# A change to a kernel

A Trainium2 kernel in Tile. Each change is traced through the code before it is run; then its result is given, and at the end why.

## The inputs

From the reference program:

~~~python
D_MODEL = 1024
BATCH = 1
SEQ = 512
DEPTH = 2
GRID_W = 64
CTX_LEN = 256
N_EVEN = (DEPTH + 1) // 2
N_ODD = DEPTH // 2
HEAD_DIM = 64
ATTN_HEADS = (D_MODEL // 2) // HEAD_DIM
ATTN_KV_HEADS = ATTN_HEADS // 4
ATTN_GROUP = ATTN_HEADS // ATTN_KV_HEADS
WINDOW = 128
ATTN_BLOCK = 128
ROPE_BASE = 10000.0
HGRN_EXPAND = 128
HGRN_WIDTH = D_MODEL // 2
HGRN_HEADS = HGRN_WIDTH // HGRN_EXPAND
HGRN_DK = HGRN_EXPAND
HGRN_DV = HGRN_EXPAND
CHUNK = 64
RET_HEADS = 4
RET_DK = D_MODEL // RET_HEADS
RET_DV = 2 * RET_DK
RET_BASE = 10000.0
FFN_HIDDEN = -(-8 * D_MODEL // (3 * 256)) * 256
A_Q = ATTN_HEADS * HEAD_DIM
A_KV = ATTN_KV_HEADS * HEAD_DIM
EVEN_PARTS = (('a_q', A_Q), ('a_k', A_KV), ('a_v', A_KV), ('b_q', HGRN_WIDTH), ('b_ff', HGRN_WIDTH),
              ('b_fb', HGRN_WIDTH), ('b_i', HGRN_WIDTH), ('b_g', HGRN_WIDTH))
EVEN_IN = A_Q + 2 * A_KV + 5 * HGRN_WIDTH
EVEN_OUT = A_Q + HGRN_HEADS * HGRN_DV
ODD_OUT = RET_HEADS * RET_DV
EPS = 1e-6
def setup_inputs(seed=0):
    out = dict(first_inputs(seed))
    for name, value in second_inputs(seed + 1).items():
        if name != "x":
            out[name + "_2"] = value
    return out
def setup_inputs(seed=0):
    import zlib
    import numpy as np
    out = dict(_drawn_inputs(seed))
    spreads = {}
    factors = {'norm_g': 3.002,
     'attn_qk_norm_g': 8.0,
     'attn_sink': 8.0,
     'hgrn_out_norm_g': 8.0,
     'hgrn_lb': 8.0,
     'conv_dw_b_2': 11.458,
     'conv_ln_b_2': 20.404,
     'diff_lambda_k2_2': 11.322,
     'post_mix_w_2': 4.056,
     'pre_mlp_w_2': 3.759,
     'post_mlp_w_2': 4.194,
     'conv_ln_w_2': 7.074,
     'diff_lambda_k1_2': 3.797,
     'diff_subln_w_2': 5.852,
     'delta_norm_w_2': 8.0}
    for name, (base, spread) in spreads.items():
        noise = np.random.default_rng([zlib.crc32(name.encode()), seed]).standard_normal(out[name].shape)
        drawn = base * np.exp(spread * noise) if base else spread * noise
        out[name] = jnp.asarray(drawn.astype(out[name].dtype))
    for name, factor in factors.items():
        out[name] = (out[name] * factor).astype(out[name].dtype)
    return out
~~~

## The kernel

This version passes the check below. Parts that the changes do not touch are left out, as marked.

~~~python
import math
from contextlib import ExitStack
import numpy as np
import concourse.bass as bass
import concourse.tile as tile
from concourse import mybir
F32 = mybir.dt.float32
F32R = mybir.dt.float32r
U32 = mybir.dt.uint32
I32 = mybir.dt.int32
AF = mybir.ActivationFunctionType
ALU = mybir.AluOpType
# ... lines 13 to 20 left out
def shape_constants():
# ... lines 22 to 25 left out
    same = ch[:, None] == ch[None, :]
    s, t = i[:, None], i[None, :]
    n6 = np.arange(64)
    r_, t_ = n6[:, None], n6[None, :]
    def boundary(size):
        b0 = t_ // size * size + size // 2
        qpos = (t_ >= b0)
        return np.where(qpos, (r_ >= b0) & (r_ <= t_), (r_ > t_) & (r_ < b0)) * 1.0
    m0 = t_ // 16 * 16 + 8
    mid = np.where(t_ >= m0, ((r_ >= m0) & (r_ <= t_)) * 1.0, ((r_ > t_) & (r_ < m0)) * -1.0)
    var = [(r_ <= t_) * 1.0, boundary(64), boundary(32), mid]
    tail = (r_ > t_) * 1.0
    gq = np.zeros((P, 2, 4, P))
    gk = np.zeros((P, 2, P))
    for cc in range(2):
        q = slice(64 * cc, 64 * cc + 64)
        for v in range(4):
            gq[q, 0, v, q] = var[v]
            gq[q, 1, v, q] = var[v][::-1, ::-1]
        gk[q, 0, q] = tail
        gk[q, 1, q] = tail[::-1, ::-1]
    gm = np.zeros((P, 2, 3, P))
    for v, w in enumerate((64, 32, 16)):
        blk = (i // w)[:, None] == (i // w)[None, :]
        if v < 2:
            hs, ht = (s % w) >= w // 2, (t % w) >= w // 2
            gm[:, 0, v] = blk & ~hs & ht
            gm[:, 1, v] = blk & hs & ~ht
        else:
            gm[:, 0, v] = blk & (s <= t)
            gm[:, 1, v] = blk & (s >= t)
    c["gq"], c["gk"], c["gm"] = gq.reshape(P, 1024), gk.reshape(P, 256), gm.reshape(P, 768)
    tok = np.arange(SEQ)
    inv = 10000.0 ** (-np.arange(16) / 16)
    ang = np.concatenate([(tok // 64)[:, None] * inv, (tok % 64)[:, None] * inv], -1)
    rp = np.zeros((SEQ, 2, 64))
    rp[:, 0, :32] = np.cos(ang)
    rp[:, 0, 32:] = np.cos(ang)
    rp[:, 1, :32] = -np.sin(ang)
    rp[:, 1, 32:] = np.sin(ang)
    c["rope"] = rp.reshape(4, P, 128).transpose(1, 0, 2)
    sl = np.zeros((P, 2))
    sl[:, 0] = i % 32 == 0
    sl[:, 1] = i % 32 == 1
    c["sel"] = sl
    wm = np.zeros((P, 384))
    wm[:, 0:128] = np.where(t >= s, 0.0, -1e30)
    wm[:, 256:384] = np.where(t <= s, 0.0, -1e30)
    c["winmask"] = wm
    same64 = (i // 64)[:, None] == (i // 64)[None, :]
    dm = np.zeros((P, 6, P))
    dm[:, 0] = same64 * (s <= t)
    dm[:, 1] = same64 * (s >= t)
    dm[:, 2] = same64 * (s > t)
    dm[:, 3] = same64 * (s < t)
    dm[:, 4, 0] = i < 64
    dm[:, 4, 1] = i >= 64
    dm[:, 5] = same64
    c["dm"] = dm.reshape(P, 768)
    n64 = np.arange(64)[None, :]
    dc = np.zeros((P, 3, 64))
    dc[:, 0] = i[:, None] % 64 <= n64
    dc[:, 1] = i[:, None] % 64 >= n64
    dc[:, 2] = i[:, None] % 64 == n64
    c["dmc"] = dc.reshape(P, 192)
    c["eye32"] = np.tile(np.eye(32).reshape(1, 1024), (64, 1))
    c["half"] = np.stack([i % 64 < 32, i % 64 >= 32], 1)
    c["dist"] = -np.abs(np.arange(896)[None, :] - 384 - i[:, None])
    theta = 1.0 / (10000.0 ** np.linspace(0.0, 1.0, 128))
    ang = theta[:, None] * tok[None, :]
    c["rrope"] = np.stack([np.cos(ang), np.sin(ang)], 1)
    lg = np.log(1.0 - 2.0 ** (-5.0 - np.arange(4)))
    rl = np.zeros((4, P, 896))
    rc = np.zeros((4, P, 640))
    for h in range(4):
        f, b = lg[h], lg[3 - h]
        dt = np.arange(896)[None, :] - 384 - i[:, None]
        rl[h] = np.where(dt >= 0, np.exp(f * np.maximum(dt, 0)), 0) + np.where(dt <= 0, np.exp(b * np.maximum(-dt, 0)), 0)
        dt = np.arange(640)[None, :] - 128 - i[:, None]
        rc[h] = np.exp(f * (256 + dt)) + np.exp(b * (512 - dt))
    c["ret"] = np.concatenate([rl, rc], 2) / 16.0
    return {k: np.ascontiguousarray(v, dtype=np.float32) for k, v in c.items()}
BAL = ((0, 0, 0), (0, 0, 0), (0, 0, 0))
SOL = ("dve", "dve", "pool")
class Kern:
    def __init__(self, tc, I, out, tap=None):
        self.tc, self.nc, self.I, self.out = tc, tc.nc, I, out
        self._tap = tap
        self.load = {"act": 0.0, "dve": 0.0, "pool": 0.0}
        self.np = 0
        self.pd = self.px = None
    def level(self, act, dve, pool):
        self.load = {"act": 1e3 * act, "dve": 1e3 * dve, "pool": 1e3 * pool}
    def tap(self, name, ap):
        if self._tap is not None and name in self._tap:
            self.nc.sync.dma_start(self._tap[name], ap)
    def pick(self, **opts):
        e = min(opts, key=lambda k: self.load[k] + opts[k])
        self.load[e] += opts[e]
        return e
    def split(self, hi, lo, src, n, psum=False):
        nc = self.nc
        if psum:
            e = self.pick(act=60 + 0.83 * n, dve=70 + 1.04 * n)
        else:
            e = self.pick(act=90 + 0.85 * n, dve=70 + 0.52 * n, pool=160 + 0.83 * n)
        if e == "act":
            nc.scalar.copy(hi, src)
        elif e == "dve":
            nc.vector.tensor_copy(hi, src)
        else:
            self.pcopy(hi, src)
        self.sub(lo, src, hi.bitcast(F32), n, psum)
    def pcopy(self, out, src):
        self.nc.gpsimd.tensor_scalar(out=out, in0=src, scalar1=1.0, scalar2=0.0, op0=ALU.mult, op1=ALU.add)
    def scl(self, out, src, s, n):
        nc = self.nc
        e = self.pick(act=100 + 0.85 * n, dve=130 + 0.52 * n, pool=250 + 0.83 * n)
        if e == "act":
            nc.scalar.activation(out, src, AF.Copy, scale=s)
        elif e == "dve":
            nc.vector.tensor_scalar(out=out, in0=src, scalar1=s, scalar2=None, op0=ALU.mult)
        else:
            nc.gpsimd.tensor_scalar(out=out, in0=src, scalar1=s, scalar2=0.0, op0=ALU.mult, op1=ALU.add)
    def sub(self, out, a, b, n, psum=False):
        self.tt(out, a, b, n, ALU.subtract, psum)
    def tt(self, out, a, b, n, op, psum=False):
        nc = self.nc
        e = self.pick(dve=70 + 1.04 * n) if psum else self.pick(dve=70 + 1.04 * n, pool=110 + 2.2 * n)
        (nc.vector if e == "dve" else nc.gpsimd).tensor_tensor(out=out, in0=a, in1=b, op=op)
    def mul(self, out, a, b, n):
        self.tt(out, a, b, n, ALU.mult)
    def evac(self, out, ps, n):
        nc = self.nc
        if self.pick(act=60 + 0.83 * n, dve=70 + 1.04 * n) == "act":
            nc.scalar.copy(out, ps)
        else:
            nc.vector.tensor_copy(out, ps)
    def wload(self, w, cols, r0=0, kt=KT):
        n = sum(c[1] for c in cols)
        t = self.p_raw.tile([P, 2048], F32, tag="raw", name="raw")
        raw = t[:, :kt * n].rearrange("p (k c) -> p k c", k=kt)
        v = w[r0:r0 + kt * P].rearrange("(k p) c -> p k c", p=P)
        o = 0
        for c0, m in cols:
            self.nc.sync.dma_start(raw[:, :, o:o + m], v[:, :, c0:c0 + m])
            o += m
        return raw
    def wsplit(self, src):
        _, a, b = src.shape
        hi = self.p_whl.tile([P, 1024], F32R, tag="wh", name="wh")
        lo = self.p_whl.tile([P, 1024], F32R, tag="wl", name="wl")
        h = hi[:, :a * b].rearrange("p (a b) -> p a b", a=a)
        l = lo[:, :a * b].rearrange("p (a b) -> p a b", a=a)
        self.split(h, l, src, a * b)
        return h, l
    def dense_fm(self, w, cols, srcs, evac, r0=0, kt=KT, pools=None):
        raw = self.wload(w, cols, r0, kt)
        n_ct = raw.shape[2] // P
        for j in range(n_ct):
            wh, wl = self.wsplit(raw[:, :, j * P:(j + 1) * P])
            for i, (sh, sl, n) in enumerate(srcs):
                ps = self.psum()
                for k in range(kt):
                    self.mm3(ps[:, :n], wh[:, k], wl[:, k], sh[:, k, :n], sl[:, k, :n], k == 0, k == kt - 1)
                evac(j, i, ps[:, :n])
    def dense_fm_k(self, w, c0, n_ct, src, evac):
# ... lines 193 to 220 left out
        kept, raw = {}, {}
# ... lines 222 to 240 left out
    def dense_tok(self, w, cols, srcs, evac, kt=KT, banks=None):
# ... lines 242 to 250 left out
        if banks:
            sh, sl, _ = srcs[0]
            pss = [b() for b in banks]
# ... lines 254 to 273 left out
    def banks(self, es, dense, other=0):
        self.np += 1
        self.pd = es.enter_context(self.tc.tile_pool(name=f"pd{self.np}", bufs=dense, space=PSUM))
        self.px = es.enter_context(self.tc.tile_pool(name=f"px{self.np}", bufs=other, space=PSUM)) if other else None
    def psum(self, shape=None):
        return self.pd.tile(shape or [P, 512], F32, tag="mm", name="mm")
# ... lines 280 to 282 left out
        return self.px.tile(shape or [P, 512], F32, tag="ax", name="ax")
# ... lines 284 to 286 left out
        mm = self.nc.tensor.matmul
        mm(ps, ah, bh, start=first, stop=False)
        mm(ps, ah, bl, start=False, stop=False)
        mm(ps, al, bh, start=False, stop=last)
# ... lines 291 to 305 left out
        r = pool.tile([P, P], F32, tag="vrow", name=name)
# ... lines 307 to 314 left out
        nc, I = self.nc, self.I
# ... lines 316 to 355 left out
        raw = self.wload(self.I["mod_w"][l], [(u * 256, 256)])
# ... lines 357 to 411 left out
    def rstd_bcast(self, pool, tiles, n, nfeat, eps, bufs=2, gtag=None, ps=None):
# ... lines 413 to 458 left out
        nc, I = self.nc, self.I
# ... lines 460 to 487 left out
        nc, I = self.nc, self.I
        w = I["even_w_in"][0]
        st = {}
# ... lines 491 to 519 left out
        mm = nc.tensor.matmul
# ... lines 521 to 613 left out
        nc, I = self.nc, self.I
# ... lines 615 to 641 left out
        vh = pool.tile([P, 6, 2, 64], F32R, tag="vh", name="vh")
# ... lines 643 to 692 left out
        mm = nc.tensor.matmul
# ... lines 694 to 755 left out
        nc, I = self.nc, self.I
# ... lines 757 to 799 left out
        qh = pool.tile([P, 2, 512], F32R, tag="qgh", name="qh")
        ql = pool.tile([P, 2, 512], F32R, tag="qgl", name="ql")
        kh = pool.tile([P, 2, 768], F32R, tag="kh", name="kh")
        kl = pool.tile([P, 2, 768], F32R, tag="kl", name="kl")
        cs, sn = self.rr[:, 0], self.rr[:, 1]
        for c0, dh, dl, srcs in ((0, qh, ql, [hl_]), (1024, kh, kl, [hl_, hc_])):
            keep = {}
            def ev(j, i, ps, keep=keep, dh=dh, dl=dl):
                if i == 1:
                    self.split(dh[:, j, 512:], dl[:, j, 512:], ps, 256, psum=True)
                    return
                a = pool.tile([P, 512], F32, tag="t", name="ra", bufs=5)
                b = pool.tile([P, 512], F32, tag="t", name="rb", bufs=5)
                nc.vector.tensor_tensor(out=a, in0=ps, in1=cs, op=ALU.mult)
                nc.vector.tensor_tensor(out=b, in0=ps, in1=sn, op=ALU.mult)
                self.load["dve"] += 1200
                if j == 0:
                    keep["a"], keep["b"] = a, b
                    return
                self.sub(keep["a"], keep["a"], b, 512)
                self.tt(a, a, keep["b"], 512, ALU.add)
                self.split(dh[:, 0, :512], dl[:, 0, :512], keep["a"], 512)
                self.split(dh[:, 1, :512], dl[:, 1, :512], a, 512)
            self.dense_fm(w, [(c0 + 256 * h, 256)], srcs, ev)
        return qh, ql, kh, kl
    def ret_v(self, h, pool, hl_, hc_):
        vh = pool.tile([P, 6, 512], F32R, tag="vh", name="vh")
        vl = pool.tile([P, 6, 512], F32R, tag="vl", name="vl")
        self.dense_tok(self.I["odd_w_in"][0], [(2048 + 512 * h, 512)], [hl_, hc_],
                       lambda tt, ps: self.split(vh[:, tt], vl[:, tt], ps, 512, psum=True))
        return vh, vl
    def ret_scores(self, h, pool, qk):
        nc = self.nc
        qh, ql, kh, kl = qk
        rm = pool.tile([P, 1536], F32, tag="rm", name="rm")
        nc.scalar.dma_start(rm, self.I["k_ret"][h])
        Ah = pool.tile([P, 6, 512], F32R, tag="Ah", name="Ah")
        Al = pool.tile([P, 6, 512], F32R, tag="Al", name="Al")
        for s in range(6):
            ps = self.psx()
            for f in range(2):
                sl = slice(s * P, s * P + P)
                self.mm3(ps, kh[:, f, sl], kl[:, f, sl], qh[:, f], ql[:, f], f == 0, f == 1)
            o = 384 - 128 * s if s < 4 else 896 + 128 * (5 - s)
            a = pool.tile([P, 512], F32, tag="t", name="at", bufs=5)
            nc.vector.tensor_tensor(out=a, in0=ps, in1=rm[:, o:o + 512], op=ALU.mult)
            self.load["dve"] += 602
            self.split(Ah[:, s], Al[:, s], a, 512)
        return Ah, Al
    def ret_g(self, h, pool, hl_):
        nc = self.nc
        g = [pool.tile([P, 2, 512], F32, tag=t, name="g") for t in ("qgh", "qgl")]
        for z in range(2):
            def ev(j, i, ps, z=z):
                t = g[z][:, j]
                nc.scalar.activation(t, ps, AF.Silu)
                self.load["act"] += 480
            self.dense_fm(self.I["odd_w_in"][0], [(4096 + 512 * h + 256 * z, 256)], [hl_], ev)
        return g
    def ret_out(self, h, pool, A, v, g):
        nc = self.nc
        Ah, Al = A
        vh, vl = v
        ps = []
        for d in range(4):
            p = self.psx()
            for s in range(6):
                sl = slice(d * P, d * P + P)
                self.mm3(p, vh[:, s, sl], vl[:, s, sl], Ah[:, s], Al[:, s], s == 0, s == 5)
            ps.append(p)
        rs = self.rstd_bcast(pool, ps, 512, 512, 1e-6, gtag=("t", 5))
        oh = pool.tile([P, 4, 512], F32R, tag="Ah", name="oh")
        ol = pool.tile([P, 4, 512], F32R, tag="Al", name="ol")
        for d in range(4):
            gd = g[d // 2][:, d % 2]
            nc.vector.tensor_tensor(out=gd, in0=gd, in1=rs, op=ALU.mult)
            nc.vector.tensor_tensor(out=gd, in0=ps[d], in1=gd, op=ALU.mult)
            self.load["dve"] += 1204
            self.split(oh[:, d], ol[:, d], gd, 512)
        return oh, ol
    def layer1(self):
        tc, nc, I, x, ctx = self.tc, self.nc, self.I, self.x, self.ctx
        with ExitStack() as st:
            self.banks(st, 8)
            p_h = st.enter_context(tc.tile_pool(name="h2", bufs=1, side="right"))
            hh = p_h.tile([P, KT, 768], F32R, tag="hh", name="hh")
            hl = p_h.tile([P, KT, 768], F32R, tag="hl", name="hl")
            with tc.tile_pool(name="n2", bufs=1, side="right") as p_n:
                self.norm_mod(p_n, x, SEQ, self.gs[:, 1, 0, 0], self.mpart(1, 0, 0), hh[:, :, :512], hl[:, :, :512])
                self.norm_mod(p_n, ctx, CTX, self.gs[:, 1, 1, 0], self.mpart(1, 1, 0), hh[:, :, 512:], hl[:, :, 512:])
            self.p_ctx.close()
            a = (hh[:, :, :512], hl[:, :, :512], 512)
            b = (hh[:, :, 512:], hl[:, :, 512:], 256)
            p = st.enter_context(tc.tile_pool(name="ret", bufs=1, side="right"))
            self.rr = p.tile([P, 2, 512], F32, tag="rr", name="rr")
            nc.scalar.dma_start(self.rr, I["k_rrope"])
            qk = self.ret_qk(0, p, a, b)
            v = self.ret_v(0, p, a, b)
            gate = self.mpart(1, 0, 2)
            for h in range(4):
                A = self.ret_scores(h, p, qk)
                g = self.ret_g(h, p, a)
                o = self.ret_out(h, p, A, v, g)
                if h < 3:
                    v = self.ret_v(h + 1, p, a, b)
                    qk = self.ret_qk(h + 1, p, a, b)
                self.out_proj(I["odd_w_out"][0], 512 * h, 4, [(o[0], o[1], 512)],
                              lambda ct, i, ps: self.add_gated(x, gate, ct, ps, 512))
        self.tap("x1m", x)
        self.consts2()
        with ExitStack() as st:
            self.banks(st, 6, 2)
            self.open_second(0)
            hh, hl = self.hh, self.hl
            p_f = st.enter_context(tc.tile_pool(name="ff1", bufs=1))
            for h in range(2):
                cs = slice(256 * h, 256 * h + 256)
                self.norm_mod(p_f, x[:, :, cs], 256, self.gs[:, 1, 0, 1], self.mpart(1, 0, 3), hh[:, :, cs], hl[:, :, cs])
            self.swiglu(1, p_f, [(hh, hl, 512)], [(x, self.mpart(1, 0, 5))], 4,
                        lambda h: self.norm_half(p_f, self.vec("pre_mix_w_2", 0, KT), h))
        self.tap("x1f", x)
    def vec_load(self, pool, groups, tag):
        v = self.vec_rows(pool, groups, tag + "r")
        t = pool.tile([P, P], F32, tag=tag, name=tag)
        self.nc.vector.tensor_copy(t[:, :v.shape[1]], v)
        return t
    def head_units(self, l, hsrc):
        w = self.I["w_in_2"][l]
        us = [self.wsplit(self.wload(w, [(3200, 24)]))]
        us += [self.wsplit(self.wload(w, [(1664 + 384 * z, P)])) for z in range(3)]
        pss = [self.psum()[:24], self.psum(), self.psf(), self.psf()]
        self.dense_fm_h(us, pss, hsrc)
        return pss
    def gates(self, l, pool, ps):
        nc, I = self.nc, self.I
        mm = nc.tensor.matmul
        gf = pool.tile([P, 512], F32, tag="E", name="gf", bufs=5)[:24]
        nc.vector.tensor_copy(gf, ps[:24])
        pt = self.psx()
        for tt in range(4):
            nc.tensor.transpose(pt[:, 24 * tt:24 * tt + 24], gf[:, tt * P:(tt + 1) * P], self.ident[:24, :24])
        pt3 = pt[:, :96].rearrange("p (a b) -> p a b", a=4)
        T = lambda n: pool.tile([P, 4, 12], F32, tag=n, name=n)
        beta, a, e, u, g = T("beta"), T("ga"), T("ge_"), T("gu"), T("gg")
        nc.scalar.activation(beta, pt3[:, :, 0:12], AF.Exp, scale=-1.0)
        nc.vector.tensor_scalar(out=beta, in0=beta, scalar1=1.0, scalar2=None, op0=ALU.add)
        nc.vector.reciprocal(out=beta, in_=beta)
        row = pool.tile([P, 2, 12], F32, tag="grow", name="grow")
        nc.scalar.dma_start(row[:, 0], I["delta_dt_bias_2"][l].rearrange("a b -> (a b)").partition_broadcast(P))
        nc.scalar.dma_start(row[:, 1], I["delta_A_log_2"][l].rearrange("a b -> (a b)").partition_broadcast(P))
        bc = lambda t: t.unsqueeze(1).to_broadcast([P, 4, 12])
        nc.vector.tensor_tensor(out=a, in0=pt3[:, :, 12:24], in1=bc(row[:, 0]), op=ALU.add)
        nc.vector.tensor_scalar(out=g, in0=a, scalar1=-1.0, scalar2=None, op0=ALU.mult)
        nc.vector.tensor_tensor(out=g, in0=g, in1=a, op=ALU.min)
        nc.scalar.activation(e, g, AF.Exp)
        nc.vector.tensor_scalar(out=a, in0=a, scalar1=0.0, scalar2=None, op0=ALU.max)
        nc.vector.tensor_scalar(out=u, in0=e, scalar1=2.0, scalar2=None, op0=ALU.add)
        nc.vector.reciprocal(out=u, in_=u)
        nc.vector.tensor_tensor(out=e, in0=e, in1=u, op=ALU.mult)
        nc.vector.tensor_tensor(out=u, in0=e, in1=e, op=ALU.mult)
        nc.vector.tensor_scalar(out=g, in0=u, scalar1=1.0 / 17, scalar2=None, op0=ALU.mult)
        for n in (15, 13, 11, 9, 7, 5, 3):
            nc.vector.scalar_tensor_tensor(out=g, in0=g, scalar=1.0 / n, in1=u, op0=ALU.add, op1=ALU.mult)
        nc.vector.scalar_tensor_tensor(out=g, in0=g, scalar=1.0, in1=e, op0=ALU.add, op1=ALU.mult)
        nc.vector.scalar_tensor_tensor(out=g, in0=g, scalar=2.0, in1=a, op0=ALU.mult, op1=ALU.add)
        nc.scalar.activation(row[:, 1], row[:, 1], AF.Exp)
        nc.vector.tensor_scalar(out=row[:, 1], in0=row[:, 1], scalar1=-1.0, scalar2=None, op0=ALU.mult)
# ... lines 967 to 1018 left out
        mm = nc.tensor.matmul
# ... lines 1020 to 1088 left out
        st = dict(KK=KK, gd=gd_, tk=tk, tv=tv)
# ... lines 1090 to 1101 left out
        st.update(kd=kd, Aq=Aq)
    def dview(self, t, off, dims):
        return bass.AP(tensor=t.tensor, offset=t.offset + off, ap=dims)
    def delta_solve(self, l, f, pool, st):
# ... lines 1106 to 1109 left out
        eng = nc.vector if SOL[f] == "dve" else nc.gpsimd
# ... lines 1111 to 1118 left out
        self.load[SOL[f]] += 20000 if eng is nc.vector else 36000
# ... lines 1120 to 1126 left out
        mm = nc.tensor.matmul
# ... lines 1128 to 1191 left out
        mm = nc.tensor.matmul
# ... lines 1193 to 1357 left out
                t = self.p_whl.tile([P, 1024], F32R, tag="wh", name="dqk")
# ... lines 1359 to 1377 left out
                blocks[b // 2] = (self.p_raw.tile([P, 2048], F32, tag="raw", name="dP").rearrange("p (q m c) -> p q m c", q=2, m=2),
                                  self.p_whl.tile([P, 1024], F32R, tag="wl", name="dat").bitcast(F32).rearrange("p (q k c) -> p q k c", q=2, k=4))
# ... lines 1380 to 1425 left out
        nc, I = self.nc, self.I
# ... lines 1427 to 1458 left out
    def consts2(self):
        self.p_c2 = self.es.enter_context(self.tc.tile_pool(name="c2", bufs=1, side="right"))
        with ExitStack() as st:
            self.banks(st, 2)
            tmp = st.enter_context(self.tc.tile_pool(name="c2t", bufs=1))
# ... lines 1464 to 1483 left out
    def post_norm(self, pool, y, w, w2, h):
# ... lines 1485 to 1502 left out
        self.level(0, 0, 0)
    def second(self, l):
        tc, nc, I = self.tc, self.nc, self.I
# ... lines 1506 to 1519 left out
        hs = (self.hh, self.hl, 512)
        p_dl = ExitStack()
        pool = p_dl.enter_context(tc.tile_pool(name=f"dl{l}", bufs=1))
        self.S = [[pool.tile([P, P], F32, tag=f"S{d}{i}", name="S") for i in range(2)] for d in range(2)]
        for s in self.S:
            for t in s:
                nc.gpsimd.memset(t, 0.0)
        def park(dst, act=None):
            def ev(tt, ps):
                t = pool.tile([P, 384], F32, tag="pc", name="pk", bufs=3)
                if act is None:
                    self.evac(t, ps, 384)
                else:
                    nc.scalar.activation(t, ps, act)
                nc.sync.dma_start(dst[:, tt], t)
            return ev
        banks = [self.psum, self.psum, self.psf, self.psf]
        self.level(*BAL[0])
        pss = self.head_units(l, hs)
        G = self.gates(l, pool, pss[0])
        sd, tok, OI = {}, {}, {}
        def prep(f):
            sd[f] = self.delta_prep(l, f, pool, tok[f], G)
        def scan(f):
            OI[f] = self.delta_scan(l, f, pool, psa, sd[f], G)
        def out(f):
            self.delta_out(l, f, rb, OI[f], zd, cat[:, 5 + f], G)
        rest = lambda f: sd[f]["rest"]()
        uw = lambda f: self.delta_uw(l, f, pool, sd[f], G)
        tok[0] = self.delta_proj(l, 0, pool, hs, pss[1:])
        prep(0)
        rest(0)
        tok[1] = self.delta_proj(l, 1, pool, hs)
        prep(1)
        rest(1)
        self.conv_proj(l, pool, hs, hd)
        uw(0)
        tok[2] = self.delta_proj(l, 2, pool, hs)
        acc = self.conv_taps(l, cv, hd)
        self.level(*BAL[1])
        prep(2)
        scan(0)
        uw(1)
        self.dense_tok(w, [(2816, 384)], [hs], park(zd, AF.Silu), banks=banks)
        self.dense_tok(w, [(1280, 384)], [hs], park(vd), banks=banks)
        self.diff_proj(l, pool, hs, qk)
        p_hs.close()
        p_rb = ExitStack()
        rb = p_rb.enter_context(tc.tile_pool(name=f"rb{l}", bufs=1, side="right"))
        out(0)
        scan(1)
        rest(2)
        uw(2)
        out(1)
        scan(2)
        self.level(0, 0, 100)
        out(2)
        self.level(*BAL[2])
        self.diff(l, rb, qk, vd, cat, lambda f: self.conv_norm(l, rb, acc, cat) if f == 1 else None)
        p_rb.close()
        p_cv.close()
        p_dl.close()
        p_ps.close()
        with ExitStack() as st:
            E = st.enter_context
            self.p_x = ExitStack()
            self.x = x = self.p_x.enter_context(tc.tile_pool(name=f"x2{l}", bufs=1)).tile([P, KT, SEQ], F32, tag="x", name="x")
            nc.sync.dma_start(x, xs)
            if l == 0:
                self.open_second(1)
            else:
                self.open_h("h5")
            y = E(tc.tile_pool(name=f"y{l}", bufs=1, side="right")).tile([P, KT, 512], F32, tag="y", name="y")
            self.banks(st, 6, 2)
            hh, hl = self.hh, self.hl
            def evy(ct, cs, ps, first=False):
                if first:
                    self.evac(y[:, ct], ps, 512)
                else:
                    n = ps.shape[1]
                    nc.vector.tensor_tensor(out=y[:, ct, cs], in0=ps, in1=y[:, ct, cs], op=ALU.add)
                    self.load["dve"] += 70 + 1.04 * n
            p_f = E(tc.tile_pool(name=f"ml{l}", bufs=1, side="right"))
            for k in range(KT):
                t = p_f.tile([P, 512], F32, tag="rl", name="ct", bufs=3)
                nc.sync.dma_start(t, cat[:, k])
                self.split(hh[:, k], hl[:, k], t, 512)
            parts = [(hh[:, k], hl[:, k]) for k in range(KT)]
            wo = I["w_out_2"][l]
            self.out_proj(wo, 0, 2, [(hh, hl, 512)], lambda ct, i, ps: evy(ct, None, ps, True))
            self.out_halves(wo, 256, parts[2:], evy, lambda h: self.post_norm(
                p_f, y, self.vec("post_mix_w_2", KT * l, KT), self.vec("pre_mlp_w_2", KT * l, KT), h))
            self.tap(f"x{2 + l}m", x)
            w = self.vec("post_mlp_w_2", KT * l, KT)
            def done(h):
                self.post_add(p_f, y, w, h)
                if l == 0:
                    self.norm_half(p_f, self.vec("pre_mix_w_2", KT, KT), h)
            self.mlp(l, p_f, (hh, hl, 512), y, evy, done)
            self.tap(f"x{2 + l}f", x)
        if l:
            self.p_hs.close()
    def mlp(self, l, pool, hs, y, evy, done, chunk=4):
        nc, I = self.nc, self.I
        wi, wo = I["w_ff1_2"][l], I["w_ff2_2"][l]
        r2 = pool.tile([P, 512], F32, tag="r2", name="r2")
        def first(j0):
            Hh = pool.tile([P, chunk, 512], F32R, tag="Hh", name="Hh", bufs=2)
            Hl = pool.tile([P, chunk, 512], F32R, tag="Hl", name="Hl", bufs=2)
            def ev(j, i, ps, base=0, c0=0):
                n = ps.shape[1]
                cs = slice(c0, c0 + n)
                t = pool.tile([P, 512], F32, tag="rl", name="rl", bufs=3)[:, :n]
                nc.scalar.activation(t, ps, AF.Relu)
                self.load["act"] += 60 + 0.83 * n
                self.mul(t, t, r2[:, cs], n)
                self.mul(t, t, t, n)
                self.split(Hh[:, base + j, cs], Hl[:, base + j, cs], t, n)
            if j0 == 0:
                us = []
                for b in range(0, chunk, 2):
                    raw = self.wload(wi, [(P * b, 256)])
                    us += [self.wsplit(raw[:, :, j * P:(j + 1) * P]) for j in range(2)]
                pss = [self.psum() for _ in us]
                def mid(h):
                    cs = slice(256 * h, 256 * h + 256)
                    nc.scalar.copy(r2[:, cs], self.rstd_bcast(pool, [self.x[:, k, cs] for k in range(KT)], 256, D, 1e-6))
                    for j, ps in enumerate(pss):
                        ev(j, 0, ps[:, cs], c0=256 * h)
                self.dense_fm_h(us, pss, hs, mid)
                return Hh, Hl
            for b in range(0, chunk, 2):
                self.dense_fm(wi, [(P * (j0 + b), 256)], [hs], lambda j, i, ps, b=b: ev(j, i, ps, b))
            return Hh, Hl
        H = first(0)
        for j0 in range(0, 32 - 2 * chunk, chunk):
            nxt = first(j0 + chunk)
            self.out_proj(wo, P * j0, chunk, [(*H, 512)], lambda ct, i, ps: evy(ct, slice(0, 512), ps, j0 == 0))
            H = nxt
        parts = [(h[:, k], l_[:, k]) for h, l_ in (H, first(32 - chunk)) for k in range(chunk)]
        self.out_halves(wo, P * (32 - 2 * chunk), parts, evy, done)
    def run(self, upto=99):
        tc, nc, I = self.tc, self.nc, self.I
        with ExitStack() as es:
            E = es.enter_context
            self.es = es
            self.p_dram = E(tc.tile_pool(name="scratch", bufs=1, space=bass.MemoryType.DRAM))
            self.p_const = E(tc.tile_pool(name="const", bufs=1))
            self.p_raw = E(tc.tile_pool(name="raw", bufs=2))
            self.p_whl = E(tc.tile_pool(name="whl", bufs=4))
            self.layer0(es, upto)
            if upto >= 2:
                self.layer1()
            if upto >= 3:
                self.second(0)
            if upto >= 4:
                self.second(1)
            if upto < 2:
                self.p_ctx.close()
            with tc.tile_pool(name="outp", bufs=2) as po, ExitStack() as st:
                self.banks(st, 8)
                self.transpose_out(self.x, self.out, po)
            self.p_x.close()
    def layer0(self, es, upto):
        tc, nc, I = self.tc, self.nc, self.I
        xd = self.p_dram.tile([P, KT, 768], F32, tag="xd", name="xd")
        ps_a = ExitStack()
        self.banks(ps_a, 3, 3)
# ... lines 1688 to 1697 left out
        with tc.tile_pool(name="st", bufs=1) as p_s:
# ... lines 1699 to 1720 left out
        self.banks(ps_a, 2, 2)
# ... lines 1722 to 1752 left out
        if upto >= 1:
            with ExitStack() as ff:
                self.banks(ff, 8)
# ... lines 1756 to 1767 left out
def body(tc, I, out, tap=None, upto=99):
# ... lines 1769 to 1780 left out
    arrays, I = {}, {}
# ... lines 1782 to 1784 left out
        I[name] = nc.dram_tensor(f"in_{name}_dram", a.shape, mybir.dt.from_np(a.dtype), kind="ExternalInput").ap()
# ... lines 1786 to 1790 left out
~~~

## The check

Each version is built for the chip and then run in the instruction-level simulator with its race detector on. The run must end, and the outputs must be finite and agree with the reference within bounds. A version can fail by a data race, a semaphore race, a deadlock, NaN or inf, wrong values, a read of memory that it has not written, or a refusal by the build. The simulator fills memory that was never written with NaN and refuses most reads of bytes that still belong to an earlier tile. Tile gives a tile its slot at its first write; tiles of one tag take their slots in the order in which the code first writes them, while other ready work may be reordered; a deadlock over slots is found when the kernel is built.

## Change 1, to the kernel above

~~~diff
--- before.py
+++ after.py
@@ -880,7 +880,7 @@
     def layer1(self):
         tc, nc, I, x, ctx = self.tc, self.nc, self.I, self.x, self.ctx
         with ExitStack() as st:
-            self.banks(st, 8)
+            self.banks(st, 6, 2)
             p_h = st.enter_context(tc.tile_pool(name="h2", bufs=1, side="right"))
             hh = p_h.tile([P, KT, 768], F32R, tag="hh", name="hh")
             hl = p_h.tile([P, KT, 768], F32R, tag="hl", name="hl")
~~~

### Trace

1. The diff has one hunk, in `layer1`: `self.banks(st, 8)` becomes `self.banks(st, 6, 2)`. It touches the PSUM pools `pd…` and `px…` of the first `with` block. Tag `mm` goes from 8 slots to 6, and a second pool with tag `ax` and 2 slots appears, so `self.px` is a pool where it was None. No shapes, indices, SBUF tags or hand-written semaphores change.

2. Space. `banks` opens `bufs=dense` and `bufs=other`, and each tile defaults to `[P, 512]` F32. That is 2048 bytes per partition, one bank. 6 + 2 = 8 banks, and the Trainium skill's PSUM page gives eight 2 KiB banks per partition. The sum before was also 8. Does an earlier pool still hold banks here? The sum has not grown, so PSUM space closes.

3. Who allocates from `ax`? The printed tail of the helper is `return self.px.tile(shape or [P, 512], F32, tag="ax", name="ax")`. The three lines before it are left out. Since `ret_scores` calls `self.psx()` and the old `layer1` had `px` None, they must hold a fallback to the dense pool for that case. With `px` now a pool, the printed return is the one that applies. It passes no `bufs`, so `ax` has the pool's 2 slots.

4. `mm` with 6 slots. In `dense_fm` one `ps = self.psum()` is filled by the k loop, then consumed by `evac(j, i, ps[:, :n])`. In `ret_qk`, `ev` at j=0 keeps only the SBUF tiles `a` and `b`, not `ps`, so the bank is free after the two multiplies by `cs` and `sn`. `ret_g` reads its `ps` once with Silu. Nothing printed holds more than six dense tiles. The bodies of `out_proj` and of the no-`banks` path of `dense_tok` are left out, so they are not judged here.

5. `ret_scores` on `ax`, s = 0..5. Trip 0 writes slot 0, and the multiply by `rm[:, o:o + 512]` is its only reader. Trip 1 uses slot 1. Trip 2 takes slot 0 after trip 0's multiply, which needs `rm`, a DMA that depends on no PSUM tile, and a `t` slot. The `t` slots turn over through `split`, which writes `Ah` and `Al`. Trip 5 takes slot 1 after trip 3. Two slots only narrow the overlap here.

6. `ret_out` on `ax`, d = 0..3. The loop runs `p = self.psx()`, six `mm3` into `p`, then `ps.append(p)`. No reader of `p` stands inside the loop. Trip d=0 takes one slot and d=1 the other, once the score tiles are read. Trip d=2 needs a slot at its first `mm3`. Does anything release ps[0] or ps[1] by then?

7. The readers of ps[0] come after the loop. First is `rs = self.rstd_bcast(pool, ps, 512, 512, 1e-6, gtag=("t", 5))`, whose body is left out but which receives all four tiles as the features of one norm. Second is `nc.vector.tensor_tensor(out=gd, in0=ps[d], in1=gd, op=ALU.mult)`, where `gd` was just multiplied by `rs`. A slot is free only after the last accessor, so ps[0] is released after that multiply at d=0.

8. Following the chain: the multiply on ps[0] needs `gd`, which needs `rs`. `rs` is computed from all four tiles, ps[2] and ps[3] included. ps[2]'s first matmul needs the slot of ps[0] or ps[1], and ps[1]'s release likewise waits for `rs`. The cycle is closed: ps[2] write → ps[0] or ps[1] release → `rs` → ps[2] write.

9. Could reordering break it? Tiles of one tag are first written in code order, so ps[2] cannot precede ps[0] and ps[1], and any two of the four tiles held would leave the other two waiting. With the former single pool of 8, the four tiles fitted with four slots over, which is why the loop could be written this way. Any `ax` tile that `rstd_bcast` takes itself would come later still and does not matter.

10. Remaining places: `consts2` and the second `with` block call `banks` anew after `st` closes, so they do not inherit the new split. `norm_mod` runs before the heads, and its body is left out.

11. Weighing: space and operand legality close, and no new unordered access is seen since Tile places the waits. The cycle at head h=0 in `ret_out` holds on every schedule, and a slot deadlock is found when the kernel is built, before any value is computed. The forecast is a deadlock, on two `ax` slots against four tiles held together.

Verdict before the run: it deadlocks (chance of passing: 3 in 100).

### Result

The version deadlocked.

~~~text
DeadlockException: Deadlock detected!
Tile dwr_14933 (needed by I-14934, InstDMACopy from kernel.py::309) is waiting for a slot of tag 'vrow' of pool 'c2t' (bufs=1); all of that tag's slots are held by cwr_14927.
Tile rm_13550 (needed by I-13551, InstDMACopy from kernel.py::835) is waiting for a slot of tag 'rm' (without tag= or offset=, a tile's tag is its name) of pool 'ret' (bufs=1); all of that tag's slots are held by rm_12676.
Tile ax_12036 (needed by I-12037, InstMatmult from kernel.py::288) is waiting for a slot of tag 'ax' (without tag= or offset=, a tile's tag is its name) of pool 'px4' (bufs=2); all of that tag's slots are held by ax_11998, ax_12017.
Tile vh_12138 (needed by I-12185, InstTensorCopy from kernel.py::133) is waiting for a slot of tag 'vh' (without tag= or offset=, a tile's tag is its name) of pool 'ret' (bufs=1); all of that tag's slots are held by vh_11618.
Tile mm_12332 (needed by I-12333, InstMatmult from kernel.py::288) is waiting for a slot of tag 'mm' (without tag= or offset=, a tile's tag is its name) of pool 'pd4' (bufs=6); all of that tag's slots are held by mm_12160, mm_12187, mm_12214, mm_12241, mm_12268, mm_12295.
Tile raw_12748 (needed by I-12749, InstDMACopy from kernel.py::171) is waiting for a slot of tag 'raw' (without tag= or offset=, a tile's tag is its name) of pool 'raw' (bufs=2); all of that tag's slots are held by raw_12528, raw_12602.
Tile wh_12530 (needed by I-12532, InstTensorCopy from kernel.py::133) is waiting for a slot of tag 'wh' (without tag= or offset=, a tile's tag is its name) of pool 'whl' (bufs=4); all of that tag's slots are held by wh_12328, wh_12361, wh_12402, wh_12462.
If the tiles on a line above must be live at the same time, raise bufs= for their tag or give some of them another tag.
  line 1787, in kernel: with tile.TileContext(nc, schedule_with_timeline_sim=True) as tc:
~~~

## Trying a fix

Steps 6 to 8 found this fault. The message's `ax_12036` is ps[2] at head 0, waiting on tag `ax` of pool `px4` (bufs=2), whose slots are held by `ax_11998` and `ax_12017`, ps[0] and ps[1]. The four tiles need four slots of one tag.

~~~diff
--- before.py
+++ after.py
@@ -863,5 +863,5 @@
         ps = []
         for d in range(4):
-            p = self.psx()
+            p = self.psum()
             for s in range(6):
                 sl = slice(d * P, d * P + P)
~~~

The four held output tiles now come from `mm`, leaving two of its six slots, while both `ax` slots are free of them. The left-out `rstd_bcast` needs a PSUM tile from one pool or the other, and up to two fit in either. Later `ret_v` tiles come behind in code order. The total stays eight banks. The remaining risk is a left-out helper that holds more than two tiles there, which seems unlikely. Chance of passing: 92 in 100.

The patched version passed the check.

The run confirms the cure, in the simulator and not on a chip: `self.banks(st, 6, 2)` stays, and the four output tiles find slots. "Need four slots of one tag" is too strong: they need four slots, which two tags could share. The forecast guessed at the left-out `rstd_bcast`; the pass does not show its pool. Given up are `ax` for these tiles and four of six `mm` slots while they are held. No other printed place needs mending.

## Why change 1 failed

The rule is in the section on the check: a tile takes its slot at its first write, and a deadlock over slots is found when the kernel is built. Tiles that are each read again after a result computed from all of them must therefore find slots together. Before the change `self.banks(st, 8)` left `px` None, and `psx()` presumably fell back to the dense pool (its lines are left out), whose eight slots held all four.

On a chip. The build stops while the instructions are being ordered, so no program exists and nothing reaches a chip.

The trace in hindsight. The trace reached the real cause; steps 6 to 8 decided it, and they hold. Step 3 inferred a fallback in `psx` from left-out lines; step 7 took the use of all four tiles by `rstd_bcast` from its call, its body being left out. Step 4 left `out_proj` and `dense_tok` open: the patched version passes with six `mm` slots, four of them held for a time by the output tiles, so six suffice for both.

To carry over. When a change splits a PSUM pool into two, count for each tag how many tiles are live together before the first one's last reader, as in a loop that appends tiles to a list for a later norm; an unchanged bank total does not show that each tag still has enough slots.
